# A change to a kernel

A Trainium2 kernel in Tile. Each change is traced through the code before it is run; then its result is given, and at the end why.

## The inputs

From the reference program:

~~~python
D_MODEL = 1024
BATCH = 1
SEQ = 512
DEPTH = 2
GRID_W = 64
CTX_LEN = 256
HEAD_DIM = 64
ROPE_BASE = 10000.0
NEG_INF = -1e30
EPS = 1e-6
POOL_WINDOWS = (2, 4, 8, 16)
POOL_GROUPS = 4
POOL_GROUP_DIM = 64
POOL_W = POOL_GROUPS * POOL_GROUP_DIM
NA_HEADS = 4
NA_ROWS = 8
NA_COLS = 16
NA_W = NA_HEADS * HEAD_DIM
SWA_HEADS = 4
SWA_KV_HEADS = 2
SWA_WINDOW = 128
SWA_BLOCK = 128
MLA_HEADS = 4
MLA_Q_RANK = 256
MLA_KV_RANK = 128
MLA_NOPE = 64
MLA_ROPE = 32
MLA_V = 64
MLA_Q_BLOCK = 128
MLA_SCALE = (MLA_NOPE + MLA_ROPE) ** -0.5
N_BRANCH = 4
BRANCH_W = 256
FFN_HIDDEN = -(-8 * D_MODEL // (3 * 256)) * 256
OFF_NA_K = 0
OFF_NA_V = OFF_NA_K + NA_W
OFF_SWA_K = OFF_NA_V + NA_W
OFF_SWA_V = OFF_SWA_K + SWA_KV_HEADS * HEAD_DIM
OFF_MLA_CKV = OFF_SWA_V + SWA_KV_HEADS * HEAD_DIM
OFF_MLA_KR = OFF_MLA_CKV + MLA_KV_RANK
KV_COLS = OFF_MLA_KR + MLA_ROPE
OFF_NA_Q = KV_COLS
OFF_SWA_Q = OFF_NA_Q + NA_W
OFF_MLA_CQ = OFF_SWA_Q + SWA_HEADS * HEAD_DIM
F32 = jnp.float32
def setup_inputs(seed: int = 0) -> dict:
    key = jax.random.key(seed)
    ks = jax.random.split(key, 24)
    D = D_MODEL
    L = DEPTH
    def nrm(k, shape, s):
        return jax.random.normal(k, shape, F32) * s
    return {
        "x": nrm(ks[0], (BATCH, SEQ, D), 1.0),
        "c": nrm(ks[1], (BATCH, D), 1.0),
        "ctx": nrm(ks[2], (BATCH, CTX_LEN, D), 1.0),
        "c_ctx": nrm(ks[3], (D,), 1.0),
        "ada_w": nrm(ks[4], (L, D, 6 * D), D ** -0.5),
        "ada_b": nrm(ks[5], (L, 6 * D), 0.01),
        "norm1_g": 1.0 + nrm(ks[6], (L, D), 0.1),
        "norm2_g": 1.0 + nrm(ks[7], (L, D), 0.1),
        "w_in": nrm(ks[8], (L, D, IN_COLS), D ** -0.5),
        "pool_w": nrm(ks[9], (L, POOL_GROUPS, POOL_GROUP_DIM, POOL_GROUP_DIM), POOL_GROUP_DIM ** -0.5),
        "pool_scale": 1.0 + nrm(ks[10], (L, POOL_W), 0.1),
        "na_rpb": nrm(ks[11], (L, NA_HEADS, 2 * NA_ROWS - 1, 2 * NA_COLS - 1), 0.1),
        "swa_sink": nrm(ks[12], (L, SWA_HEADS), 0.5),
        "mla_q_norm": 1.0 + nrm(ks[13], (L, MLA_Q_RANK), 0.1),
        "mla_kv_norm": 1.0 + nrm(ks[14], (L, MLA_KV_RANK), 0.1),
        "mla_w_uq": nrm(ks[15], (L, MLA_Q_RANK, MLA_HEADS * (MLA_NOPE + MLA_ROPE)), MLA_Q_RANK ** -0.5),
        "mla_w_uk": nrm(ks[16], (L, MLA_KV_RANK, MLA_HEADS, MLA_NOPE), MLA_KV_RANK ** -0.5),
        "mla_w_uv": nrm(ks[17], (L, MLA_KV_RANK, MLA_HEADS, MLA_V), MLA_KV_RANK ** -0.5),
        "w_branch": nrm(ks[18], (L, N_BRANCH, BRANCH_W, D), BRANCH_W ** -0.5),
        "w_out": nrm(ks[19], (L, D, D), D ** -0.5),
        "ffn_w1": nrm(ks[20], (L, D, FFN_HIDDEN), D ** -0.5),
        "ffn_w3": nrm(ks[21], (L, D, FFN_HIDDEN), D ** -0.5),
        "ffn_w2": nrm(ks[22], (L, FFN_HIDDEN, D), FFN_HIDDEN ** -0.5),
        "final_norm_g": 1.0 + nrm(ks[23], (D,), 0.1),
    }
def setup_inputs(seed=0):
    import zlib
    import numpy as np
    out = dict(_drawn_inputs(seed))
    spreads = {}
    factors = {'ada_b': 2.736, 'na_rpb': 8.0, 'swa_sink': 8.0, 'mla_q_norm': 8.0, 'mla_kv_norm': 3.281}
    for name, (base, spread) in spreads.items():
        noise = np.random.default_rng([zlib.crc32(name.encode()), seed]).standard_normal(out[name].shape)
        drawn = base * np.exp(spread * noise) if base else spread * noise
        out[name] = jnp.asarray(drawn.astype(out[name].dtype))
    for name, factor in factors.items():
        out[name] = (out[name] * factor).astype(out[name].dtype)
    return out
~~~

## The kernel

This version passes the check below. Parts that the changes do not touch are left out, as marked.

~~~python
from collections import deque
from contextlib import ExitStack
import numpy as np
import concourse.bass as bass
import concourse.tile as tile
from concourse import mybir
from concourse.masks import make_identity
from concourse._compat import with_exitstack
F32 = mybir.dt.float32
F32R = mybir.dt.float32r
I32 = mybir.dt.int32
AF = mybir.ActivationFunctionType
# ... lines 13 to 16 left out
D = 1024
NX = 512
NC_ = 256
NT = NX + NC_
KD = D // 128
# ... lines 22 to 24 left out
GRID_W = 64
PADW = 47
MLA_SCALE = 96 ** -0.5
EPS = 1e-6
O_NA_K, O_NA_V, O_SWA_K, O_SWA_V, O_CKV, O_KR = 0, 256, 512, 640, 768, 896
O_NA_Q, O_SWA_Q, O_CQ, O_POOL, O_GATE = 928, 1184, 1440, 1696, 1952
PL = (0, NX)
PC = (NX, NT)
class Stream:
    def __init__(self):
        self.jobs, self.gen, self.job, self.late = deque(), None, None, []
    def add(self, run, load=None):
        job = {"run": run, "load": load, "w": None, "done": False}
        self.jobs.append(job)
        return job
# ... lines 40 to 42 left out
    def defer(self, us, fn, key=None):
        self.late.append([us, fn, key])
    def need(self, *keys):
        while any(e[2] in keys for e in self.late):
            e = next(e for e in self.late if e[2] in keys)
            self.late.remove(e)
            e[1]()
# ... lines 50 to 71 left out
    def until(self, job, late=True):
        while not job["done"]:
            self.step()
        if late:
            self.flush()
# ... lines 77 to 90 left out
def kernel_body(ctx: ExitStack, tc: tile.TileContext, a: dict, out: bass.AP):
    nc = tc.nc
    cp = ctx.enter_context(tc.tile_pool(name="cp", bufs=1))
    hp = ctx.enter_context(tc.tile_pool(name="hp", bufs=1))
    xp = ctx.enter_context(tc.tile_pool(name="xp", bufs=1))
    wp = ctx.enter_context(tc.tile_pool(name="wp", bufs=1))
    rp = ctx.enter_context(tc.tile_pool(name="rp", bufs=1))
    tp = ctx.enter_context(tc.tile_pool(name="tp", bufs=1))
    pp = ctx.enter_context(tc.tile_pool(name="pp", bufs=1, space=PSUM))
    dp = ctx.enter_context(tc.tile_pool(name="dp", bufs=1, space=DRAM))
    ctx.enter_context(tc.manual_schedule(engines={mybir.EngineType.SP}))
    RBUFS = {"q": 4, "k": 4, "v": 4, "y": 8, "c": 7}
    def big(tag, shape, dtype, name):
        return rp.tile(shape, dtype, tag=tag, name=name, bufs=RBUFS[tag])
    def tmp(shape, dtype, name):
        return tp.tile(shape, dtype, tag="t", name=name, bufs=7)
    def psum(tag, name, n=512):
        return pp.tile([128, 512], F32, tag=tag, name=name, bufs={"mm": 3, "sc": 2, "tr": 2, "pv": 1}[tag])[:, :n]
    def act_copy(o, i, scale=1.0):
        nc.scalar.activation(out=o, in_=i, func=AF.Copy, scale=scale)
    def sub_hi(o, i, hi):
        nc.vector.tensor_tensor(out=o, in0=i, in1=hi.bitcast(F32), op=ALU.subtract)
    def mm3(ps, ah, al, bh, bl, start, stop):
        nc.tensor.matmul(ps, ah, bh, start=start, stop=False)
        nc.tensor.matmul(ps, ah, bl, start=False, stop=False)
        nc.tensor.matmul(ps, al, bh, start=False, stop=stop)
    def split_w(raw, shape, name, tiles=None):
        hi, lo = tiles or (wp.tile(shape, F32R, tag="w" + t, name=name + t, bufs=4) for t in ("hi", "lo"))
        act_copy(hi, raw)
        cur["lo"].tensor_tensor(out=lo, in0=raw, in1=hi.bitcast(F32), op=ALU.subtract)
        return hi, lo
    def load_w(src, shape, name, tiles=None):
        raw = wp.tile(shape, F32, tag="wraw", name=name + "r", bufs=3)
        nc.sync.dma_start(raw, src)
        return split_w(raw, shape, name, tiles)
    def slab(w, c0, name, r0=0, kn=KD, keep=None):
        out = []
        for k in range(0, kn, 4):
            n = min(4, kn - k)
            src = w[r0 + 128 * k:r0 + 128 * (k + n), c0:c0 + 128].rearrange("(k p) c -> p k c", p=128)
            tiles = [big(keep, [128, n, 128], F32R, name + t) for t in ("hi", "lo")] if keep else None
# ... lines 132 to 136 left out
    st = Stream()
    cur = {"side": 0, "lo": nc.gpsimd, "wants": (1.0, 1.5, 1.0, 1.0)}
    def mm_piece(ps, w, h, piece):
        kn = w[-1][2] + w[-1][3]
        s0, s1 = piece
        for hi, lo, k0, n in w:
            for j in range(n):
                hh, hl = h[k0 + j]
                mm3(ps, hi[:, j, :], lo[:, j, :], hh[:, s0:s1], hl[:, s0:s1], k0 + j == 0, k0 + j == kn - 1)
            ada_run(cur["side"])
            yield n * 3 * (s1 - s0) / 2400
    def feat_job(w, c0, name, pieces, post):
        def run(ws):
            for p in pieces:
                ps = psum("mm", "ps_" + name, p[1] - p[0])
                yield from mm_piece(ps, ws, cur["h"], p)
                post(ps, p)
        return st.add(run, lambda: slab(w, c0, name))
    ident = cp.tile([128, 128], F32, name="ident")
    make_identity(nc, ident)
# ... lines 157 to 187 stand in the diff
        ps = psum("sc", "ps_c", 16)
# ... lines 189 to 226 stand in the diff
            yield
            if k == KD - 1:
                row = tmp([4, 512], F32, "adar")
                act_copy(row, ps[0:4, :])
                yield
                ps2 = psum("tr", "ps_adat", 16)
                for j in range(4):
# ... lines 234 to 241 stand in the diff
            if next(ada, 0) == 0:
                return
    def newton(src, n, mean):
        v, y, t = (cp.tile([128, 8], F32, tag=f"nw{c}", name=f"nw{c}", bufs=2)[:, :n] for c in "vyt")
        V = nc.vector
        V.tensor_scalar(out=v, in0=src, scalar1=mean, scalar2=EPS, op0=ALU.mult, op1=ALU.add)
        V.tensor_scalar(out=t.bitcast(I32), in0=v.bitcast(I32), scalar1=1, scalar2=None, op0=ALU.logical_shift_right)
        V.tensor_scalar(out=y.bitcast(I32), in0=t.bitcast(I32), scalar1=-1, scalar2=0x5F3759DF, op0=ALU.mult, op1=ALU.add)
        for _ in range(3):
            V.scalar_tensor_tensor(out=t, in0=y, scalar=-0.5, in1=v, op0=ALU.mult, op1=ALU.mult)
            V.tensor_tensor(out=t, in0=t, in1=y, op=ALU.mult)
            V.scalar_tensor_tensor(out=y, in0=t, scalar=1.5, in1=y, op0=ALU.add, op1=ALU.mult)
        return y
    def square_add(acc, src, first):
        if first:
            nc.scalar.activation(out=acc, in_=src, func=AF.Square)
        else:
            sq = tmp([128, src.shape[1]], F32, "nsq")
# ... lines 260 to 263 left out
        ps = psum("tr", "ps_ssq", 2 * nt)
# ... lines 265 to 272 left out
        ps = psum("sc", "ps_rstd", n)
        nc.tensor.matmul(ps, ones, dg, start=True, stop=True)
        return ps
    class Norm:
# ... lines 277 to 287 left out
        def apply(self, piece):
            s0, s1 = piece
            n, cond = s1 - s0, 0 if s0 < NX else 1
            rstd = rstd_rows(self.dg[piece], n)
            for k in range(KD):
                sh, sc = (mods[self.l][:, b + k, cond:cond + 1] for b in self.b)
                t = tmp([128, n], F32, "nh")
                nc.vector.scalar_tensor_tensor(out=t, in0=cur["x"][k][:, s0:s1], scalar=sc, in1=rstd, op0=ALU.mult, op1=ALU.mult)
                hh, hl = (t_[:, s0:s1] for t_ in cur["h"][k])
                nc.scalar.activation(out=hh, in_=t, func=AF.Identity, bias=sh)
                nc.vector.scalar_tensor_tensor(out=hl, in0=t, scalar=sh, in1=hh.bitcast(F32), op0=ALU.add, op1=ALU.subtract)
    def new_h():
        return [(hp.tile([128, NT], F32R, name=f"hh{k}", tag=f"hh{k}"), hp.tile([128, NT], F32R, name=f"hl{k}", tag=f"hl{k}"))
                for k in range(KD)]
    def new_x(name, n):
        return [xp.tile([128, n], F32, name=f"{name}{k}", tag=f"x{k}") for k in range(KD)]
    def x_half(t, j):
        rows = a["x"][0, 128 * t:128 * t + 128] if t < 4 else a["ctx"][0, 128 * (t - 4):128 * (t - 3)]
        return rows[:, 512 * j:512 * j + 512]
    def transposed(tiles, k, piece, name):
        s0, s1 = piece
        ps = psum("mm", name, s1 - s0)
# ... lines 310 to 336 stand in the diff
    for t in range(6):
# ... lines 338 to 367 stand in the diff
        w_in = a["w_in"][l]
        pieces = (PL,) if last else (PL, PC)
        split = ((0, 256), (256, 512)) if last else (PL, PC)
        TQ = NX if last else NT
# ... lines 372 to 378 stand in the diff
        def tm_jobs():
            ps = []
            def load(k):
                raw = wp.tile([128, 416], F32, tag="wraw", name="tmr", bufs=3)
                for o, c0, n in ((0, O_NA_V, 256), (256, O_SWA_V, 128), (384, O_KR, 32)):
                    nc.sync.dma_start(raw[:, o:o + n], w_in[128 * k:128 * k + 128, c0:c0 + n])
# ... lines 385 to 391 stand in the diff
                    mm3(ps[t], hh[:, c], hl[:, c], w[0], w[1], k == 0, k == KD - 1)
                yield 18 * 416 / 2400
                if k == KD - 1:
                    for t in range(6):
                        v = tmp([128, 416], F32, "tmv")
# ... lines 397 to 405 stand in the diff
            def halves():
                for e in range(2):
                    v = big("v", [128, 6, 128], F32R, "v")
                    act_copy(v[:, :, 0:64], raw[:, :, e, :])
                    sub_hi(v[:, :, 64:128], raw[:, :, e, :], v[:, :, 0:64])
                    vs.append(v)
            def load():
                src_fn(raw.rearrange("p t h d -> p t (h d)"))
                st.defer(6.0, halves, key)
            st.defer(wait, load, key)
            return vs
        def na_v(pr, wait):
            def src(flat):
                lat = vst[0:NX, 128 * pr:128 * pr + 128].rearrange("(r c) d -> c r d", c=GRID_W)
                for i in range(3):
                    nc.scalar.dma_start(flat[:, i, :], lat[8 + 16 * i:24 + 16 * i])
                nc.scalar.dma_start(flat[0:64, 3, :], lat[0:8])
                nc.scalar.dma_start(flat[64:128, 3, :], lat[56:64])
                nc.scalar.dma_start(flat[:, 4:6, :], vst[NX:NT, 128 * pr:128 * pr + 128].rearrange("(t p) d -> p t d", p=128))
            return load_v(src, wait, f"nav{pr}")
        def swa_v():
            return load_v(lambda flat: nc.scalar.dma_start(flat, vst[:, 256:384].rearrange("(t p) d -> p t d", p=128)), 0.0, "swv")
        def pool_job(i, ys):
# ... lines 429 to 434 stand in the diff
                        nc.sync.dma_start(wr[64 * g:64 * g + 64, 64 * g:64 * g + 64], a["pool_w"][l, 2 * i + g])
                    w_.extend(cp.tile([128, 128], F32R, tag="pw" + t, name="pw" + t) for t in "hl")
                    act_copy(w_[0], wr)
                    sub_hi(w_[1], wr, w_[0])
                return w_
            def post(ps, piece):
                s0, s1 = piece
                n = s1 - s0
                if s0 == 0:
                    y.extend(pair("y", TQ, "yp"))
                    ys.append(y)
                b0 = big("v", [128, 528], F32, "pb")
                nc.vector.memset(b0[:, 0:8], 0.0)
                nc.vector.memset(b0[:, n + 8:n + 16], 0.0)
                act_copy(b0[:, 8:n + 8], ps)
                prev, lo, hi, both = b0, 1, n + 16, (1, 3)[i]
                for j in range((2, 4)[i]):
                    dst = big("k", [128, 528], F32, "pb")
                    rows = slice(0, 128) if j < both else slice(64, 128)
                    if j == 0:
                        x0, x1 = prev[:, 0:hi - 1], prev[:, 1:hi]
                    else:
                        q = 1 << (j - 1)
                        lo, hi = lo + q, hi - q
                        x0, x1 = prev[rows, lo - q:hi - q], prev[rows, lo + q:hi + q]
                    nc.vector.tensor_tensor(out=dst[rows, lo:hi], in0=x0, in1=x1, op=ALU.add)
                    if j >= both:
                        nc.vector.tensor_copy(dst[0:64, 8:n + 8], prev[0:64, 8:n + 8])
                    prev = dst
                m = big("v", [128, n], F32, "pm")
                u = b0[:, 8:n + 8]
                nc.vector.scalar_tensor_tensor(out=m, in0=prev[:, 8:n + 8], scalar=pedge[:, i, 16:17], in1=u, op0=ALU.mult, op1=ALU.subtract)
                for e, c0 in ((0, 0), (8, n - 8)):
                    c = slice(c0, c0 + 8)
                    nc.vector.tensor_tensor(out=m[:, c], in0=prev[:, c0 + 8:c0 + 16], in1=pedge[:, i, e:e + 8], op=ALU.mult)
                    nc.vector.tensor_tensor(out=m[:, c], in0=m[:, c], in1=u[:, c], op=ALU.subtract)
                mhi, mlo = y[0][:, s0:s1], y[1][:, s0:s1]
                def halves():
# ... lines 473 to 486 stand in the diff
                return (slab(w_in, O_GATE + D * i + 128 * m, "gate"),
# ... lines 488 to 494 stand in the diff
                    merged[m] = xp.tile([128, TQ], F32, tag=f"x{m}", name="mg")
                if i == 3:
                    mh[m] = pair("qkvc"[m // 2], TQ, "mh")
                for s0, s1 in pieces:
                    n = s1 - s0
                    pg = psum("mm", "ps_gate", n)
                    yield from mm_piece(pg, w[0], cur["h"], (s0, s1))
                    py = psum("mm", "ps_y", n)
                    for k in range(2):
                        mm3(py, w[1][0][:, k, :], w[1][1][:, k, :], y[k][0][:, s0:s1], y[k][1][:, s0:s1], k == 0, k == 1)
                    t = tmp([128, n], F32, "gt")
                    nc.scalar.activation(out=t, in_=pg, func=AF.Tanh, scale=0.5)
# ... lines 507 to 517 left out
        def stat(name):
            return cp.tile([128, 1], F32, tag=name, name=name, bufs=4)
        def p_tile():
            return rp.tile([128, NT], F32, tag="p", name="p", bufs=3)
        def neg(mx, scale=-1.0):
# ... lines 523 to 530 left out
        def attend(heads):
            def turn(ps, ch, res):
                jobs, where = [], []
# ... lines 534 to 538 left out
                for g0 in range(0, len(jobs), 4):
                    grp = jobs[g0:g0 + 4]
                    n = 128 * len(grp)
                    tr = psum("tr", "tr", n)
                    for j, (qi, c0) in enumerate(grp):
                        nc.tensor.transpose(tr[:, 128 * j:128 * j + 128], ps[qi][0][:, c0:c0 + 128], ident)
                    ph, pl = (rp.tile([128, 512], F32R, tag=t, name=t, bufs=3)[:, :n] for t in ("ph", "pl"))
# ... lines 546 to 550 left out
            def product(ch, where, probs, out):
                acc = psum("pv", "pv", 256)
                i, nmm = 0, 2 * len(ch)
                for (v, rows, uses), s in zip(ch, where):
                    q0, nq, c = uses[0][0], len(uses), 128 * (s % 4)
# ... lines 556 to 648 left out
        def na_q_job(pr):
            q = []
            def post(ps, piece):
                if not q:
                    q.extend(new_q())
                split_q(ps, piece, q, True)
            return feat_job(w_in, O_NA_Q + 128 * pr, "naq", pieces, post), q
# ... lines 656 to 670 left out
            def add():
                for v, (j0, nj) in enumerate(((8, 24), (0, 32), (0, 24))):
                    nc.vector.tensor_tensor(out=bt[:, v, :nj, :], in0=raw[:, :, j0:j0 + nj].rearrange("p r j -> p j r"),
                                            in1=nam[:, v, :nj, :], op=ALU.add)
# ... lines 675 to 744 left out
        def swa_heads(g, kd, kl, q, v, y):
            def tile_p(e, b):
                sink = sinkb[:, l, 2 * g + e:2 * g + e + 1]
                b0, b1 = max(b - 1, 0), min(b + 1, 3)
# ... lines 749 to 780 left out
        def slab_uq(pr):
            raw = wp.tile([128, 2, 2, 96], F32, tag="wraw", name="uqr", bufs=3)
# ... lines 783 to 790 left out
        def rope_keys():
            krt = tmp([128, 2, 4, 16], F32, "krt")
            nc.sync.dma_start(krt, a["k_kr"])
            t1, t2 = (tmp([128, 4, 16], F32, "krx") for _ in range(2))
            x1, x2 = kr[:, 0:4, 0:16], kr[:, 0:4, 16:32]
            cs, sn = krt[:, 0], krt[:, 1]
            nc.vector.tensor_tensor(out=t1, in0=x1, in1=sn, op=ALU.mult)
            nc.vector.tensor_tensor(out=t2, in0=x2, in1=sn, op=ALU.mult)
            nc.vector.tensor_tensor(out=x1, in0=x1, in1=cs, op=ALU.mult)
            nc.vector.tensor_tensor(out=x1, in0=x1, in1=t2, op=ALU.subtract)
            nc.vector.tensor_tensor(out=x2, in0=x2, in1=cs, op=ALU.mult)
            nc.vector.tensor_tensor(out=x2, in0=x2, in1=t1, op=ALU.add)
        def rope_rows_job(kt):
            def run(_):
                kt.extend([new_k(2), new_k(2)])
                for s0, s1 in (PL, PC):
                    ps = psum("mm", "ps_kr", s1 - s0)
                    for i in range(s0 // 128, s1 // 128):
                        nc.tensor.transpose(ps[0:32, 128 * i - s0:128 * i - s0 + 128], kr[:, i, :], ident)
                    for e in range(2):
                        act_copy(kt[e][0][64:96, s0:s1], ps[0:32])
                    for e in range(2):
# ... lines 813 to 819 stand in the diff
                    box.extend(dst())
                s0, s1 = piece
                n = s1 - s0
                hi, lo = (t[:, s0:s1] for t in box[i])
                act_copy(hi, ps)
                sub_hi(lo, ps, hi)
                if i == 0:
                    acc_[piece] = tmp([128, n], F32, "nacc")
                acc = acc_[piece]
                square_add(acc, ps, i == 0)
                if i < len(box) - 1:
                    return
                def stats():
                    dg = rstd_diag(acc, n, 1.0 / (128 * len(box)))
                    def rest():
                        rstd = rstd_rows(dg, n)
                        for j, b in enumerate(box):
# ... lines 837 to 843 stand in the diff
                st.defer(2.0, stats)
            jobs = [feat_job(w_in, c0 + 128 * i, name, pieces_, lambda ps, p, i=i: keep(i, ps, p)) for i in range((1, 2)[name == "cq"])]
            return jobs[-1], box
        def mla_q_job(pr, tab, cq):
            qs = []
            def run(wq):
                for e in range(2):
                    q = new_q()
                    qs.append(q)
                    for s0, s1 in pieces:
                        n = s1 - s0
                        ps = psum("mm", "ps_uq", n)
                        for k in range(2):
                            mm3(ps, wq[0][:, k, e, :], wq[1][:, k, e, :], cq[k][0][:, s0:s1], cq[k][1][:, s0:s1], k == 0, k == 1)
                        src = ps[0:96]
                        if s0 == 0:
                            f, t = tmp([128, 512], F32, "qf"), tmp([128, 512], F32, "qt")
                            nc.vector.tensor_tensor(out=f[0:96], in0=ps[0:96], in1=tab[0:96], op=ALU.mult)
                            nc.vector.tensor_tensor(out=t[64:96], in0=ps[96:128], in1=tab[96:128], op=ALU.mult)
                            nc.vector.tensor_tensor(out=f[64:96], in0=f[64:96], in1=t[64:96], op=ALU.add)
                            src = f[0:96]
                        act_copy(q[0][0:96, s0:s1], src)
                        sub_hi(q[1][0:96, s0:s1], src, q[0][0:96, s0:s1])
                        yield 6 * n / 2400
            return st.add(run, lambda: slab_uq(pr)), qs
        def mla_k_job(pr, ck, kt):
            def run(wk):
                for s0, s1 in (PL, PC):
                    ps = psum("mm", "ps_uk", s1 - s0)
                    mm3(ps, wk[0], wk[1], ck[0][:, s0:s1], ck[1][:, s0:s1], True, True)
                    for e in range(2):
                        r = slice(64 * e, 64 * e + 64)
                        act_copy(kt[e][0][0:64, s0:s1], ps[r])
                        sub_hi(kt[e][1][0:64, s0:s1], ps[r], kt[e][0][0:64, s0:s1])
                    yield 3 * (s1 - s0) / 2400
            return st.add(run, lambda: load_w(a["mla_w_uk"][l].rearrange("c h d -> c (h d)")[:, 128 * pr:128 * pr + 128], [128, 128], "uk"))
        def mla_v_job(ck, vs):
            def run(wv):
                vs.extend(big("v", [128, 6, 128], F32R, "v") for _ in range(4))
                for t0 in range(0, 6, 2):
                    ps = psum("mm", "ps_uv").rearrange("p (t c) -> p t c", t=2)
                    for t in range(2):
                        c = slice(128 * (t0 + t), 128 * (t0 + t) + 128)
                        mm3(ps[:, t, :], ck[0][:, c], ck[1][:, c], wv[0], wv[1], True, True)
                    for e in range(4):
                        act_copy(vs[e][:, t0:t0 + 2, 0:64], ps[:, :, 64 * e:64 * e + 64])
                    for e in range(4):
                        sub_hi(vs[e][:, t0:t0 + 2, 64:128], ps[:, :, 64 * e:64 * e + 64], vs[e][:, t0:t0 + 2, 0:64])
                    yield 6 * 256 / 2400
            return st.add(run, lambda: load_w(a["mla_w_uv"][l].rearrange("c h d -> c (h d)"), [128, 256], "uv"))
        def mla_heads(qs, kt, v, y):
# ... lines 895 to 897 left out
            def tile_p(e, b):
# ... lines 899 to 909 left out
                nc.scalar.activation(out=p[:, NX:NT], in_=sx, func=AF.Exp, bias=nm, scale=MLA_SCALE, accum_out=s2)
                nc.vector.tensor_tensor(out=s1, in0=s1, in1=s2, op=ALU.add)
                normalise(p, NT, s1)
# ... lines 913 to 916 left out
            heads = []
            for half in range(2):
                heads += two_heads(y, lambda e: of(e, half), nat_view(256 * half))
            if not last:
                heads += two_heads(y, lambda e: ctx_att(lambda ps, i: qk3(ps, e, NX + 128 * i, NX, NC_), v[e], None, MLA_SCALE), nat_view(NX))
            return heads
        def mix():
# ... lines 924 to 946 stand in the diff
            for m in range(4):
                g = gate_job(0, y_pool, m)
            st.need("bias0", "nav0")
            st.drive(attend(na_heads(k0, q0, v0, bias[0:2], y_na[0])))
            jk, k1 = na_k_job(1)
            tab = [big("c", [128, 512 + 128 * i], F32, "tab") for i in range(2)]
            nc.sync.dma_start(tab[0], a["k_rope"][:, 0, :])
            nc.sync.dma_start(tab[1][:, 0:512], a["k_rope"][:, 1, :])
            nc.sync.dma_start(tab[1][:, 512:640], a["k_swap"])
            tab = [tab[0], tab[1][:, 0:512], tab[1][:, 512:640]]
            vs = swa_v()
# ... lines 958 to 964 stand in the diff
            st.drive(attend(na_heads(k1, q1, v1, bias[2:4], y_na[1])))
# ... lines 966 to 972 stand in the diff
                gate_job(1, y_na, m)
            st.need("swv")
            heads = [h for g, q in enumerate((qs0, qs1)) for h in swa_heads(g, ks[g], ks[2 + g], q, vs[g], y_swa[g])]
            st.drive(attend(heads))
            kt, vm = [], []
            rope_rows_job(kt)
            mtab = big("c", [128, 512], F32, "mtab")
            nc.sync.dma_start(mtab, a["k_mrope"])
            mla_v_job(ck[0], vm)
            gate_job(1, y_na, 6)
            mla_k_job(0, ck[0], kt)
            _, qm = mla_q_job(0, mtab, cq)
            st.until(gate_job(1, y_na, 7))
            y_mla = [pair("y", TQ, "ym") for _ in range(2)]
# ... lines 987 to 990 left out
            _, qm = mla_q_job(1, mtab, cq)
# ... lines 992 to 1039 left out
        def project_jobs(w, name, h_, b, new_norm, first, rest, r0=0, kn=KD):
# ... lines 1041 to 1056 left out
            def run(m, w_):
                late = new_norm and rest and m >= 4
                if late:
                    kept[m] = w_
                yield from go(m, w_, (first,) if late else (first, *rest))
# ... lines 1062 to 1075 left out
        _, nm2 = project_jobs(a["w_out"][l], "wo", mh, 16, lambda: Norm(l, 2, TQ), split[0], split[1:])
# ... lines 1077 to 1084 left out
        def first_ffn_job(g):
            def run(w):
                g.append(pair("q", TQ, "g"))
                for i, p in enumerate(split):
                    ps = []
                    for j in range(2):
                        ps.append(psum("mm", "ps_w13", p[1] - p[0]))
                        yield from mm_piece(ps[j], w[j], cur["h"], p)
                        if i == 0:
                            (nm2[0].stats, nm2[0].apply)[j](split[1])
                    swiglu(g[0], *ps, p)
# ... lines 1096 to 1111 left out
        for part in PARTS:
# ... lines 1113 to 1120 left out
            if end:
                make = (lambda: Norm(1, 0, NX)) if last else (lambda: Norm(1, 1, NT))
            j, nm = project_jobs(a["ffn_w2"][l], "w2", g, 40, make, PL, pieces[1:], 128 * hc0, part)
            hc0 += part
        st.until(j)
        norm = nm[0]
        if not last:
            ada_run(1000)
            cur["side"] = 0
# ... lines 1130 to 1145 stand in the diff
            o = tmp([128, 512], F32, "o")
            ps = psum("mm", "ps_o")
            for k in range(4):
                nc.tensor.transpose(ps[:, 128 * k:128 * k + 128], xs[4 * j + k][:, 128 * t:128 * t + 128], ident)
            nc.vector.tensor_copy(o, ps)
            nc.sync.dma_start(out[0, 128 * t:128 * t + 128, 512 * j:512 * j + 512], o)
_INS = ["x", "c", "ctx", "c_ctx", "ada_w", "ada_b", "norm1_g", "norm2_g", "w_in", "pool_w", "pool_scale", "na_rpb", "swa_sink",
        "mla_q_norm", "mla_kv_norm", "mla_w_uq", "mla_w_uk", "mla_w_uv", "w_branch", "w_out", "ffn_w1", "ffn_w3", "ffn_w2",
        "final_norm_g"]
_OUTS = [((1, 512, 1024), "float32")]
def _angles(n, dim):
# ... lines 1157 to 1159 left out
    row, col = (t // GRID_W).astype(np.float32), (t % GRID_W).astype(np.float32)
    ang = np.concatenate([row[:, None] * inv, col[:, None] * inv], axis=-1).astype(np.float64)
    return np.cos(ang).astype(np.float32), np.sin(ang).astype(np.float32)
def _constants():
# ... lines 1164 to 1173 left out
    cr, sr = _angles(NX, 32)
# ... lines 1175 to 1182 left out
    for v, (blk, first, nj) in enumerate(((0, 0, 24), (1, 8, 32), (3, 40, 24))):
        cq = 16 * blk + c16
        lo = np.clip(cq - 8, 0, 48)
# ... lines 1186 to 1189 left out
    q, kk = np.arange(128)[:, None], np.arange(128)[None]
# ... lines 1191 to 1203 left out
def kernel(**inputs):
# ... lines 1205 to 1215 left out
    for i, (shape, dtype) in enumerate(_OUTS):
        outs.append(nc.dram_tensor(f"out_{i}_dram", shape, mybir.dt.from_np(np.dtype(dtype)), kind="ExternalOutput").ap())
# ... lines 1218 to 1221 left out
~~~

## The check

Each version is built for the chip and then run in the instruction-level simulator with its race detector on. The run must end, and the outputs must be finite and agree with the reference within bounds. A version can fail by a data race, a semaphore race, a deadlock, NaN or inf, wrong values, a read of memory that it has not written, or a refusal by the build. The simulator fills memory that was never written with NaN and refuses most reads of bytes that still belong to an earlier tile. Tile gives a tile its slot at its first write; tiles of one tag take their slots in the order in which the code first writes them, while other ready work may be reordered; a deadlock over slots is found when the kernel is built.

## Change 1, to the kernel above

~~~diff
--- before.py
+++ after.py
@@ -157,31 +157,42 @@
     ones = cp.tile([128, 128], F32, name="ones")
     nc.vector.memset(ones, 1.0)
     swm = cp.tile([128, 384], F32, name="swm")
-    nc.sync.dma_start(swm, a["k_swmask"])
     pedge = cp.tile([128, 2, 17], F32, name="pedge")
-    nc.sync.dma_start(pedge, a["k_pool"])
-    cols, mods = [], []
-    for l in range(2):
-        cols.append(cp.tile([128, 72], F32, name=f"cols{l}"))
-        mods.append(cp.tile([128, 48, 2], F32, name=f"mod{l}"))
     sinkb = cp.tile([128, 2, 4], F32, name="sinkb")
-    nc.sync.dma_start(sinkb, a["swa_sink"].rearrange("(o l) h -> o l h", o=1).broadcast_to([128, 2, 4]))
+    cols = cp.tile([128, 128], F32, name="cols")
+    cols2 = cp.tile([128, 18], F32, name="cols2")
+    mods = [cp.tile([128, 48, 2], F32, name=f"mod{l}") for l in range(2)]
     csp = cp.tile([128, KD, 4], F32R, name="csp")
-    cs32 = cp.tile([128, KD, 2], F32, name="cs32")
-    C_AB, C_N1, C_N2, C_PS, C_QN, C_KV = 0, 48, 56, 64, 66, 68
-    def load_cols(l):
-        rows = tmp([72, 128], F32, "rows")
-        for src, o, n in (("ada_b", C_AB, 48), ("norm1_g", C_N1, 8), ("norm2_g", C_N2, 8), ("pool_scale", C_PS, 2),
-                          ("mla_q_norm", C_QN, 2), ("mla_kv_norm", C_KV, 1)):
-            nc.scalar.dma_start(rows[o:o + n, :], a[src][l].rearrange("(r c) -> r c", c=128))
-        ps = psum("sc", "ps_rows", 69)
-        nc.tensor.transpose(ps, rows[:69, :], ident[:69, :69])
-        nc.vector.tensor_copy(cols[l][:, :69], ps)
-    def silu_c():
+    def c_ada(l, b):
+        return cols[:, 48 * l + b:48 * l + b + 4]
+    def c_norm(which, l, m):
+        c0 = 96 + 16 * which + 8 * l + m
+        return cols[:, c0:c0 + 4]
+    def c_pool(l, i):
+        return cols2[:, 2 * l + i:2 * l + i + 1]
+    def c_rms(l, n, i):
+        c0 = 4 + 2 * l + i if n == 2 else 8 + l
+        return cols2[:, c0:c0 + 1]
+    def rows_of(src):
+        return src.rearrange("l (r c) -> (l r) c", c=128)
+    def load_c():
         cr = tmp([8, 2, 128], F32, "cr")
-        ct = tmp([8, 2, 128], F32, "ct")
         nc.sync.dma_start(cr[:, 0, :], a["c"].rearrange("o (r c) -> (o r) c", c=128))
         nc.sync.dma_start(cr[:, 1, :], a["c_ctx"].rearrange("(r c) -> r c", c=128))
+        return cr
+    def load_rows(parts):
+        rows = tmp([128, 128], F32, "rows")
+        n = 0
+        for src in parts:
+            nc.sync.dma_start(rows[n:n + src.shape[0], :], src)
+            n += src.shape[0]
+        return rows, n
+    def turn_rows(rows, n, dst):
+        ps = psum("sc", "ps_rows", n)
+        nc.tensor.transpose(ps, rows[:n, :], ident[:n, :n])
+        nc.vector.tensor_copy(dst, ps)
+    def silu_c(cr):
+        ct = tmp([8, 2, 128], F32, "ct")
         nc.scalar.activation(out=ct, in_=cr, func=AF.Tanh, scale=0.5)
         nc.vector.scalar_tensor_tensor(out=ct, in0=ct, scalar=1.0, in1=cr, op0=ALU.add, op1=ALU.mult)
         nc.vector.tensor_scalar(out=ct, in0=ct, scalar1=0.5, scalar2=None, op0=ALU.mult)
@@ -189,38 +200,45 @@
         for j in range(2):
             nc.tensor.transpose(ps[:, 8 * j:8 * j + 8], ct[:, j, :], ident[:8, :8])
         src = ps.rearrange("p (j k) -> p k j", j=2)
-        nc.vector.tensor_copy(cs32, src)
         act_copy(csp[:, :, 0:2], src)
         sub_hi(csp[:, :, 2:4], src, csp[:, :, 0:2])
-    def ada_cols(l, b, src):
-        v = mods[l][:, b, :]
-        nc.vector.tensor_scalar(out=v, in0=src, scalar1=cols[l][:, C_AB + b:C_AB + b + 1], scalar2=None, op0=ALU.add)
-        kind, m = divmod(b, KD)
+    def ada_cols(l, b0, src):
+        def wide(v):
+            return v.rearrange("p (b o) -> p b o", o=1).broadcast_to([128, 4, 2])
+        v = mods[l][:, b0:b0 + 4, :]
+        nc.vector.tensor_tensor(out=v, in0=src, in1=wide(c_ada(l, b0)), op=ALU.add)
+        kind, m = divmod(b0, KD)
         if kind in (1, 4):
-            c0 = (C_N1 if kind == 1 else C_N2) + m
-            nc.vector.tensor_scalar(out=v, in0=v, scalar1=1.0, scalar2=cols[l][:, c0:c0 + 1], op0=ALU.add, op1=ALU.mult)
+            nc.vector.scalar_tensor_tensor(out=v, in0=v, scalar=1.0, in1=wide(c_norm(kind // 4, l, m)), op0=ALU.add, op1=ALU.mult)
         elif kind in (2, 5):
             nc.vector.tensor_scalar(out=v, in0=v, scalar1=0.5, scalar2=None, op0=ALU.mult)
+    ada0 = []
+    def ada_w(l, b0, k):
+        return a["ada_w"][l][128 * k:128 * k + 128, 128 * b0:128 * b0 + 512]
     def ada_all():
-        groups = [(0, b) for b in range(16, 48, 4)] + [(1, b) for b in range(0, 48, 4)]
+        groups = [(0, b) for b in (0, 8, 4, 12, *range(16, 48, 4))] + [(1, b) for b in range(0, 48, 4)]
         steps = [(l, b0, k) for l, b0 in groups for k in range(KD)]
         w = {}
         def prepare(i):
             if i >= len(steps):
                 return
             l, b0, k = steps[i]
-            raw = rp.tile([128, 512], F32, tag="p", name="adaraw", bufs=3)
-            nc.sync.dma_start(raw, a["ada_w"][l][128 * k:128 * k + 128, 128 * b0:128 * b0 + 512])
+            if i < len(ada0):
+                raw = ada0[i]
+            else:
+                raw = rp.tile([128, 512], F32, tag="p", name="adaraw", bufs=3)
+                nc.sync.dma_start(raw, ada_w(l, b0, k))
             w[i] = [rp.tile([128, 512], F32R, tag=t, name="ada" + t, bufs=3) for t in ("ph", "pl")]
             act_copy(w[i][0], raw)
-            sub_hi(w[i][1], raw, w[i][0])
+            eng = nc.gpsimd if i < len(ada0) and i % 3 == 1 else nc.vector
+            eng.tensor_tensor(out=w[i][1], in0=raw, in1=w[i][0].bitcast(F32), op=ALU.subtract)
         prepare(0)
         prepare(1)
         yield
         for i, (l, b0, k) in enumerate(steps):
             prepare(i + 2)
             if k == 0:
-                ps = psum("pv", "ps_ada")
+                ps = psum("tr" if i < len(ada0) else "pv", "ps_ada")
             wh, wl = w.pop(i)
             nc.tensor.matmul(ps[0:4, :], csp[:, k, :], wh, start=(k == 0), stop=False)
             nc.tensor.matmul(ps[0:4, :], csp[:, k, :], wl, start=False, stop=(k == KD - 1))
@@ -234,8 +252,7 @@
                     nc.tensor.transpose(ps2[:, 4 * j:4 * j + 4], row[:, 128 * j:128 * j + 128], ident[:4, :4])
                 red = cp.tile([128, 4, 2], F32, tag="adared", name="adared", bufs=1)
                 nc.vector.tensor_reduce(out=red, in_=ps2.rearrange("p (j s c) -> p j c s", s=2, c=2), axis=AX.X, op=ALU.add)
-                for j in range(4):
-                    ada_cols(l, b0 + j, red[:, j, :])
+                ada_cols(l, b0, red)
     ada = ada_all()
     def ada_run(n):
         for _ in range(n):
@@ -310,27 +327,35 @@
         for t in range(s0 // 128, s1 // 128):
             nc.tensor.transpose(ps[:, 128 * t - s0:128 * t - s0 + 128], tiles[t][:, 128 * k:128 * k + 128], ident)
         return ps
-    h = cur["h"] = new_h()
-    silu_c()
+    cur["h"] = new_h()
+    cr = load_c()
+    rows = load_rows([rows_of(a[n]) for n in ("ada_b", "norm1_g", "norm2_g")])
     xt = []
     for t in range(6):
         xt.append([big("y" if t < 4 else "c", [128, 512], F32, "xt") for _ in range(2)])
         for j in range(2):
             nc.sync.dma_start(xt[t][j], x_half(t, j))
-    ada0 = []
     for g in range(2):
         for j in range(2):
-            for kk in range(KD):
-                raw = big(("q", "k", "v")[kk % 3], [128, 512], F32, "ada0")
-                nc.sync.dma_start(raw, a["ada_w"][0][128 * kk:128 * kk + 128, 1024 * j + 512 * g:1024 * j + 512 * g + 512])
+            for k in range(KD):
+                raw = big("qkv"[k % 3], [128, 512], F32, "ada0")
+                nc.sync.dma_start(raw, ada_w(0, 8 * j + 4 * g, k))
                 ada0.append(raw)
-    for l in range(2):
-        load_cols(l)
+    nc.sync.dma_start(swm, a["k_swmask"])
+    nc.sync.dma_start(pedge, a["k_pool"])
+    nc.sync.dma_start(sinkb, a["swa_sink"].rearrange("(o l) h -> o l h", o=1).broadcast_to([128, 2, 4]))
+    silu_c(cr)
+    turn_rows(*rows, cols)
     ssq = cp.tile([128, 12], F32, tag="ssq", name="ssq")
     for t in range(6):
         for j in range(2):
             sq = tmp([128, 512], F32, "sq")
-            nc.scalar.activation(out=sq, in_=xt[t][j], func=AF.Square, accum_out=ssq[:, 2 * t + j:2 * t + j + 1])
+            col = ssq[:, 2 * t + j:2 * t + j + 1]
+            if j == 0:
+                nc.scalar.activation(out=sq, in_=xt[t][j], func=AF.Square, accum_out=col)
+            else:
+                nc.vector.tensor_tensor_reduce(out=sq, in0=xt[t][j], in1=xt[t][j], scale=1.0, scalar=0.0, op0=ALU.mult,
+                                               op1=ALU.add, accum_out=col)
     ssum = cp.tile([128, 6], F32, tag="ssum", name="ssum")
     nc.vector.tensor_reduce(out=ssum, in_=ssq.rearrange("p (t j) -> p t j", j=2), axis=AX.X, op=ALU.add)
     r = newton(ssum, 6, 1.0 / D)
@@ -338,30 +363,28 @@
         for j in range(2):
             nc.vector.tensor_scalar(out=xt[t][j], in0=xt[t][j], scalar1=r[:, t:t + 1], scalar2=None, op0=ALU.mult)
     xn = new_x("xn", NT)
-    for k in range(KD):
+    def turn_xn(k):
         tiles = [t[k // 4] for t in xt]
         act_copy(xn[k][:, 0:NX], transposed(tiles, k % 4, PL, "ps_xt"))
         nc.vector.tensor_copy(xn[k][:, NX:NT], transposed(tiles, k % 4, PC, "ps_xt"))
-    for g in range(2):
-        ps2 = psum("tr", "ps_ada0t", 16)
-        for j in range(2):
-            ps = psum("sc", "ps_ada0")
-            for kk in range(KD):
-                nc.tensor.matmul(ps[0:2, :], cs32[:, kk, :], ada0[16 * g + 8 * j + kk], start=(kk == 0), stop=(kk == KD - 1))
-            row = tmp([2, 512], F32, "ada0r")
-            act_copy(row, ps[0:2, :])
-            for b in range(4):
-                nc.tensor.transpose(ps2[:, 8 * j + 2 * b:8 * j + 2 * b + 2], row[:, 128 * b:128 * b + 128], ident[:2, :2])
-        for b in range(4):
-            for j in range(2):
-                ada_cols(0, 8 * j + 4 * g + b, ps2[:, 8 * j + 2 * b:8 * j + 2 * b + 2])
-            k = 4 * g + b
-            for c, (s0, s1) in enumerate((PL, PC)):
-                t = tmp([128, s1 - s0], F32, "nh")
-                nc.vector.tensor_scalar(out=t, in0=xn[k][:, s0:s1], scalar1=mods[0][:, 8 + k, c:c + 1],
-                                        scalar2=mods[0][:, k, c:c + 1], op0=ALU.mult, op1=ALU.add)
-                act_copy(h[k][0][:, s0:s1], t)
-                sub_hi(h[k][1][:, s0:s1], t, h[k][0][:, s0:s1])
+    def start_h(k):
+        for c, (s0, s1) in enumerate((PL, PC)):
+            t = tmp([128, s1 - s0], F32, "nh")
+            nc.vector.tensor_scalar(out=t, in0=xn[k][:, s0:s1], scalar1=mods[0][:, 8 + k, c:c + 1],
+                                    scalar2=mods[0][:, k, c:c + 1], op0=ALU.mult, op1=ALU.add)
+            hi, lo = (t_[:, s0:s1] for t_ in cur["h"][k])
+            act_copy(hi, t)
+            sub_hi(lo, t, hi)
+    ada_run(10)
+    for k in range(KD):
+        turn_xn(k)
+        ada_run(1)
+    ada_run(1)
+    for k in range(4):
+        start_h(k)
+    rows2 = load_rows([rows_of(a[n]) for n in ("pool_scale", "mla_q_norm", "mla_kv_norm")]
+                      + [a["final_norm_g"].rearrange("(r c) -> r c", c=128)])
+    turn_rows(*rows2, cols2)
     norm = None
     for l in range(2):
         last = l == 1
@@ -372,7 +395,6 @@
         vst = dp.tile([NT, 384], F32, name=f"vst{l}")
         merged = [None] * KD
         mh = [None] * KD
-        col = cols[l]
         def pair(tag, n, name):
             return [big(tag, [128, n], F32R, name + t) for t in "hl"]
         kr = cp.tile([128, 6, 32], F32, name="kr", tag="kr")
@@ -385,7 +407,7 @@
                 return split_w(raw, [128, 416], "tm")
             def run(k, w):
                 if k == 0:
-                    ps.extend(psum(("mm", "mm", "mm", "sc", "sc", "tr")[t], "ps_tm", 416) for t in range(6))
+                    ps.extend(psum(("mm", "mm", "mm", "sc", "sc", "tr" if last else "pv")[t], "ps_tm", 416) for t in range(6))
                 hh, hl = cur["h"][k]
                 for t in range(6):
                     c = slice(128 * t, 128 * t + 128)
@@ -397,9 +419,7 @@
                         act_copy(v, ps[t])
                         nc.vector.tensor_copy(kr[:, t, :], v[:, 384:416])
                         nc.scalar.dma_start(vst[128 * t:128 * t + 128, :], v[:, 0:384])
-            for k in range(KD):
-                j = st.add(lambda w, k=k: run(k, w), lambda k=k: load(k))
-            return j
+            return [st.add(lambda w, k=k: run(k, w), lambda k=k: load(k)) for k in range(KD)]
         def load_v(src_fn, wait, key):
             raw = big("c", [128, 6, 2, 64], F32, "vraw")
             vs = []
@@ -429,6 +449,8 @@
             y, w_ = [], []
             def weights():
                 if not w_:
+                    if i == 1:
+                        st.need("pool0")
                     wr = tmp([128, 128], F32, "pwr")
                     nc.vector.memset(wr, 0.0)
                     for g in range(2):
@@ -473,14 +495,14 @@
                     w = weights()
                     act_copy(mhi, m)
                     sub_hi(mlo, m, mhi)
-                    st.defer(5.0, lambda: project_(w), "pool")
+                    st.defer(5.0, lambda: project_(w), f"pool{i}")
                 def project_(w):
                     ps2 = psum("pv", "ps_pw", n)
                     mm3(ps2, w[0], w[1], mhi, mlo, True, True)
-                    sc = col[:, C_PS + i:C_PS + i + 1]
+                    sc = c_pool(l, i)
                     nc.scalar.activation(out=mhi, in_=ps2, func=AF.Copy, scale=sc)
                     nc.vector.scalar_tensor_tensor(out=mlo, in0=ps2, scalar=sc, in1=mhi.bitcast(F32), op0=ALU.mult, op1=ALU.subtract)
-                st.defer(10.0, halves, "pool")
+                st.defer(10.0, halves, f"pool{i}")
             return feat_job(w_in, O_POOL + 128 * i, "pool", pieces, post)
         def gate_job(i, y, m, before=None):
             def load():
@@ -488,7 +510,7 @@
                         block(a["w_branch"][l, i][:, 128 * m:128 * m + 128].rearrange("(k p) c -> p k c", p=128), [128, 2, 128], "wb"))
             def run(w):
                 if i == 0 and m == 0:
-                    st.need("pool")
+                    st.need("pool0", "pool1")
                 if before:
                     before(m)
                 if i == 0:
@@ -813,7 +835,7 @@
                         sub_hi(kt[e][1][64:96, s0:s1], ps[0:32], kt[e][0][64:96, s0:s1])
                     yield (s1 - s0) / 1200
             return st.add(run)
-        def rms_jobs(c0, g0, dst, pieces_, name):
+        def rms_jobs(c0, dst, pieces_, name):
             box, acc_ = [], {}
             def keep(i, ps, piece):
                 if not box:
@@ -837,7 +859,7 @@
                             hi, lo = (t[:, s0:s1] for t in b)
                             f = tmp([128, n], F32, "cf")
                             nc.vector.tensor_tensor(out=f, in0=hi.bitcast(F32), in1=lo.bitcast(F32), op=ALU.add)
-                            nc.vector.scalar_tensor_tensor(out=f, in0=f, scalar=col[:, g0 + j:g0 + j + 1], in1=rstd, op0=ALU.mult, op1=ALU.mult)
+                            nc.vector.scalar_tensor_tensor(out=f, in0=f, scalar=c_rms(l, len(box), j), in1=rstd, op0=ALU.mult, op1=ALU.mult)
                             act_copy(hi, f)
                             sub_hi(lo, f, hi)
                     st.defer(2.5, rest)
@@ -924,23 +946,39 @@
             nam = big("c", [128, 3, 32, 8], F32, "nam")
             nc.sync.dma_start(nam, a["k_namask"])
             y_pool = []
-            pool = [pool_job(i, y_pool) for i in range(2)]
-            jq0, q0 = na_q_job(0)
-            st.until(pool[0], False)
-            if norm:
+            bias, v = [], []
+            def after_tm():
+                v.extend((na_v(0, 0.0), na_v(1, 20.0)))
+                rope_keys()
+                cur["lo"] = nc.gpsimd
+            cur["lo"] = nc.vector
+            if not last:
+                tm = tm_jobs()
+                for k in range(4):
+                    st.until(tm[k], False)
+                    ada_run(5 if k < 2 else 4)
+                ada_run(1)
+                for k in range(4, KD):
+                    start_h(k)
+                jobs = [pool_job(i, y_pool) for i in range(2)]
+                jq0, q0 = na_q_job(0)
+                st.until(tm[-1], False)
+                after_tm()
+                st.until(jobs[1], False)
+            else:
+                jobs = [pool_job(i, y_pool) for i in range(2)]
+                jq0, q0 = na_q_job(0)
+                st.until(jobs[0], False)
                 norm.stats(PC)
-            st.until(pool[1], False)
-            if norm:
+                st.until(jobs[1], False)
                 norm.apply(PC)
-            cur["lo"] = nc.vector
-            tm = tm_jobs()
+                tm = tm_jobs()
+                st.until(tm[-1], False)
+                after_tm()
             jk, k0 = na_k_job(0)
             bias = [na_bias(e, nam) for e in range(2)]
-            st.until(tm, False)
-            cur["lo"] = nc.gpsimd
-            v0, v1 = na_v(0, 0.0), na_v(1, 20.0)
-            rope_keys()
             st.until(jk, False)
+            v0, v1 = v
             bias += [na_bias(2 + e, nam) for e in range(2)]
             jq1, q1 = na_q_job(1)
             y_na = [pair("y", TQ, "yn") for _ in range(2)]
@@ -958,7 +996,7 @@
             g = gate_job(0, y_pool, 4)
             st.until(g)
             _, qs0 = swa_q_job(0, tab)
-            jc, ck = rms_jobs(O_CKV, C_KV, lambda: [pair("c", NT, "ck")], (PL, PC), "ckv")
+            jc, ck = rms_jobs(O_CKV, lambda: [pair("c", NT, "ck")], (PL, PC), "ckv")
             for m in range(5, KD):
                 g = gate_job(0, y_pool, m)
             st.need("bias1", "nav1")
@@ -966,7 +1004,7 @@
             st.until(g)
             jk, ks = swa_k_job(tab)
             jq, qs1 = swa_q_job(1, tab)
-            jc, cq = rms_jobs(O_CQ, C_QN, lambda: [pair("c", TQ, "cq") for _ in range(2)], pieces, "cq")
+            jc, cq = rms_jobs(O_CQ, lambda: [pair("c", TQ, "cq") for _ in range(2)], pieces, "cq")
             st.until(jq)
             y_swa = [pair("y", TQ, "ys") for _ in range(2)]
             for m in range(6):
@@ -1130,16 +1168,10 @@
             xst = dp.tile([KD, 128, NX], F32, name="xst")
             for k in range(KD):
                 nc.scalar.dma_start(xst[k], cur["x"][k][:, 0:NX])
-    fr = tmp([8, 128], F32, "fr")
-    nc.sync.dma_start(fr, a["final_norm_g"].rearrange("(r c) -> r c", c=128))
-    ps = psum("mm", "ps_f", 8)
-    nc.tensor.transpose(ps, fr, ident[:8, :8])
-    fng = cp.tile([128, KD], F32, name="fng")
-    nc.vector.tensor_copy(fng, ps)
     xs = cur["x"]
     rstd = rstd_rows(rstd_diag(norm.acc, NX, 1.0 / D), NX)
     for k in range(KD):
-        nc.vector.scalar_tensor_tensor(out=xs[k][:, 0:NX], in0=xs[k][:, 0:NX], scalar=fng[:, k:k + 1], in1=rstd,
+        nc.vector.scalar_tensor_tensor(out=xs[k][:, 0:NX], in0=xs[k][:, 0:NX], scalar=cols2[:, 10 + k:11 + k], in1=rstd,
                                        op0=ALU.mult, op1=ALU.mult)
     for t in range(4):
         for j in range(2):
~~~

### Trace

1. The diff in order.
 - Constants: `cols` becomes one [128,128] tile, `cols2` is a new [128,18] tile, `cs32` goes, three `nc.sync` constant loads move later, and `load_c`, `load_rows`, `turn_rows` appear (tag `t`, PSUM `sc`).
 - `ada_cols` handles four blocks at once with a broadcast operand. `ada_all` puts groups (0,0), (0,8), (0,4), (0,12) first and reads `ada0` for 32 steps, with PSUM tag `tr`.
 - Start-up: `ada0` loads into q/k/v, half of the squares on VectorE, then `turn_xn`, `start_h` and counted `ada_run` calls.
 - `tm_jobs` uses `pv` in layer 0 and returns a list. Pool keys become `pool0`/`pool1`. `rms_jobs` loses `g0`.
 - `mix` reorders the jobs. The tail takes the final gain from `cols2`.

2. Column indices. `ada_b` gives 2·48 = 96 rows and each norm gives 16, for 128 in all. `c_norm(kind // 4, ...)` starts at 96 for kind 1 and 112 for kind 4; with l=1, m=4 it ends at 112+8+4+3 = 127. In `cols2`, the pool takes 0..3, q norm 4..7, kv norm 8..9 and the final gain 10..17. All of these agree with the row order in `load_rows`.

3. Group shapes. `b0` is a multiple of 4 and a kind spans 8 blocks, so no group straddles kinds. `red` is [128,4,2], `v` is [128,4,2], and `wide` repeats [128,4] over the last dim. The shapes match, and all operands are in SBUF.

4. Order of `ada0`. The load loop with g, j gives `8 * j + 4 * g` = 0, 8, 4, 12, the same as the first four groups, with eight k each. Hence `ada0[i]` belongs to `steps[i]`. The list has 32 entries before the first `next`, since the generator body starts only in `ada_run(10)`.

5. Slots of `ada0`. Per group, q takes k=0,3,6, tag k takes 1,4,7 and v takes 2,5, each tag having 4 slots. Do the later SP loads block something needed to free the slots? The releases come from `prepare`, which needs ph/pl slots. Those free at matmuls that need `csp`, from `cr`, loaded first on SP. `cols` comes from `rows`, loaded second. Nothing here waits for a later SP load, so the chain moves.

6. The split on GpSimd in `prepare` reads `raw` and `w[i][0]` and writes `w[i][1]`, all SBUF, so the Trainium skill's PSUM page (GpSimd cannot touch PSUM) is not violated.

7. PSUM `tr` has two slots. A group's `ps_ada` and its `ps2` use both; the row copy frees the first before the next group's first matmul. No cycle.

8. Next question: does `start_h(k)` read finished modulation? It reads `mods[0][:, 8 + k, c:c + 1]` and `mods[0][:, k, c:c + 1]`. For k = 0..3 that needs groups (0,0) and (0,8). Yields in the generator: one after `prepare(1)`, one after each step's matmuls, and one after `act_copy(row, ps[0:4, :])` when k is 7. The transposes, reduction and `ada_cols` come after that last yield.

9. Counting resumptions.
 - Call 1: `prepare(0)`, `prepare(1)`.
 - Calls 2 to 9: steps 0 to 7.
 - Call 10: row copy of group (0,0). `ada_run(10)` ends here.
 - Call 11 (k=0 of the `turn_xn` loop): `ada_cols(0, 0, red)`, then step 8.
 - Call 14: step 11.
 - Call 18 (k=7): step 15, the last matmul pair of group (0,8).
 - Call 19 (the lone `ada_run(1)`): row copy of group (0,8), then the yield.
 `ada_cols(0, 8, red)` would run in call 20.

10. Could another call come in between? `ada_run` does exactly n `next` calls, since a bare `yield` returns None, which is not 0. `mm_piece` also calls it, but no job has run yet, and `turn_xn` calls only `transposed` and copies. The next lines are `for k in range(4): start_h(k)`. So at that point `mods[0]` holds blocks 0..3 only; blocks 8..11 have no write.

11. Could Tile order the read after the later write? Tile takes dependencies from the order in which instructions are traced, so the later `ada_cols(0, 8, ...)` write becomes a write after this read and must wait for it. The `tensor_scalar` in `start_h(0)` takes its `scalar1` from `mods[0][:, 8, 0:1]`, bytes of a `cp` tile with its own name that no instruction has written. On every schedule it reads unwritten memory, filled with NaN in the simulator.

12. The second half, as a cross-check of the count. In `mix`, calls 5+5+4+4 = 18 bring the total to 37, and `ada_run(1)` makes 38. Group (0,4) finishes in call 29 and (0,12) in call 38. So `start_h(4..7)` does find its blocks; the shortfall is one call in the first half only.

13. Call 38 also begins step 32, whose `ps_ada` is tag `pv`, held by the sixth `ps_tm` until `tm[7]`. Do the remaining `tm` jobs depend on it? They need `h[4..7]`, from blocks finished in call 29 and earlier in the same call, and weights; the matmul waiting for `pv` can be passed by other ready work on TensorE. It does not close a cycle as printed.

14. Remaining places. `pool1` weights call `st.need("pool0")`, which drains that key's entries, including the `project_` entry added meanwhile. `after_tm` fills `v` before `v0, v1 = v`. `cols2` is written before any pool or rms use.

15. Forecast: the fault met first is the read in `start_h(0)` of modulation blocks 8..11 that call 20 would write, certain on every schedule. The `pv` wait of step 13 is only a possibility. NaN further on would be its consequence, so the failure should show as a read of unwritten memory.

Verdict before the run: it reads memory that it has not written, or goes out of bounds (chance of passing: 4 in 100).

### Result

The version deadlocked.

~~~text
DeadlockException: Deadlock detected!
Tile pwh_1282 (needed by I-1284, InstActivation from kernel.py::110) is waiting for a slot of tag 'pwh' (without tag= or offset=, a tile's tag is its name) of pool 'cp' (bufs=1); all of that tag's slots are held by pwh_1153.
Tile ps_pw_1229 (needed by I-1230, InstMatmult from kernel.py::114) is waiting for a slot of tag 'pv' of pool 'pp' (bufs=1); all of that tag's slots are held by ps_ada_781.
Tile gatehi_1825 (needed by I-1827, InstActivation from kernel.py::110) is waiting for a slot of tag 'whi' of pool 'wp' (bufs=4); all of that tag's slots are held by gatehi_1422, gatehi_1428, gatehi_1601, gatehi_1607.
Tile gater_2020 (needed by I-2021, InstDMACopy from kernel.py::124) is waiting for a slot of tag 'wraw' of pool 'wp' (bufs=3); all of that tag's slots are held by gater_1823, gater_1829, wbr_1837.
Tile wbhi_1835 (needed by I-1839, InstActivation from kernel.py::110) is waiting for a slot of tag 'wbhi' (without tag= or offset=, a tile's tag is its name) of pool 'wp' (bufs=2); all of that tag's slots are held by wbhi_1432, wbhi_1611.
Tile ph_1666 (needed by I-1668, InstActivation from kernel.py::110) is waiting for a slot of tag 'ph' (without tag= or offset=, a tile's tag is its name) of pool 'rp' (bufs=3); all of that tag's slots are held by ph_1510, ph_1519, ph_1657.
Tile tr_1783 (needed by I-1784, InstMatmult from kernel.py::566) is waiting for a slot of tag 'tr' (without tag= or offset=, a tile's tag is its name) of pool 'pp' (bufs=2); all of that tag's slots are held by tr_1661, tr_1762.
Tile p_1797 (needed by I-1800, InstCustomDveAnt from kernel.py::709) is waiting for a slot of tag 'p' (without tag= or offset=, a tile's tag is its name) of pool 'rp' (bufs=3); all of that tag's slots are held by p_1636, p_1687, p_1733.
[cut]
~~~

## Trying a fix

`ps_pw_1229` waits for the only `pv` slot, held by `ps_ada_781`. Only steps from 32 on take `pv`, so call 38, the `ada_run(1)` in `mix`, wrote it: after `ada_cols(0, 12, red)` it falls into step 32. The row copy that frees it follows step 39, whose calls likely come after the attention. The later `ada` halves then queue behind attention's `ph` tiles (1510, 1519 and 1657 held), whose products queue behind `ps_pw_1229`: a cycle. The other printed waits follow from it; the message is cut. Step 13 saw the wait but not the cycle. A repair can stop after group four and also prepare nothing from steps 32 and 33, which would hold two of three `ph` slots. Steps 9 and 10's missing call needs curing too.

~~~diff
--- before.py
+++ after.py
@@ -237,5 +237,6 @@
         yield
         for i, (l, b0, k) in enumerate(steps):
-            prepare(i + 2)
+            if i + 2 not in (len(ada0), len(ada0) + 1):
+                prepare(i + 2)
             if k == 0:
                 ps = psum("tr" if i < len(ada0) else "pv", "ps_ada")
@@ -254,4 +255,9 @@
                 nc.vector.tensor_reduce(out=red, in_=ps2.rearrange("p (j s c) -> p j c s", s=2, c=2), axis=AX.X, op=ALU.add)
                 ada_cols(l, b0, red)
+                if i + 1 == len(ada0):
+                    yield
+                    prepare(i + 1)
+                    prepare(i + 2)
+                    yield
     ada = ada_all()
     def ada_run(n):
@@ -380,5 +386,5 @@
         turn_xn(k)
         ada_run(1)
-    ada_run(1)
+    ada_run(2)
     for k in range(4):
         start_h(k)
@@ -958,5 +964,4 @@
                     st.until(tm[k], False)
                     ada_run(5 if k < 2 else 4)
-                ada_run(1)
                 for k in range(4, KD):
                     start_h(k)
~~~

Start-up now makes 20 calls, so blocks 8 to 11 are written before `start_h(0)`; 18 more in `mix` make 38, which ends at the new yield with no `pv`, `ph` or `pl` tile open. The next call prepares steps 32 and 33, as the first call did before the change. Step 16 keeps one `tr` slot into `mix`, where `ps_tm` uses `pv`. Left-out scheduling and later slots remain the risk, but the counts make a pass likely. Chance of passing: 77 in 100.

The patched version passed the check.

The pass bears out that the sum left open in `pv` was the fault, and the new `yield` cures it; no chip ran it. The place of the later calls was a guess at left-out lines, and no printed wait names an `ada` half, so that link of the cycle is inferred. That a repair has to skip preparing steps 32 and 33 is unproven, and that gate gives up their early loads. "No `pv`" at call 38 holds for `ada` only: `ps_tm` still has the slot.

## Why change 1 failed

Slots of a tag go to tiles in the order in which the code first writes them, so a tile in a one-buffer tag blocks the tag's later users until its last use can run; that rule is Tile's, applied to the code. Before the change the first modulation was made in `sc` and `tr`, and the printed lines make no counted call before the pool.

The build stops while the instructions are being ordered, so no program exists and nothing reaches a chip.

The trace in hindsight. Step 13 went wrong. It saw that call 38 opens `ps_ada` in `pv`, asked only whether the `tm` jobs depend on it, and ended "It does not close a cycle as printed." It never asked who finishes steps 33 to 39, nor who takes `pv` next. `cur` starts with `"side": 0`, so `ada_run(cur["side"])` in the pool jobs advances nothing unless an unprinted line changes it. The printed `psum("pv", "ps_pw", n)` and `"pv": 1` name the next claimant.

Step 14 checked that `st.need("pool0")` drains its entries in the trace, not that their PSUM slot could be had. Step 15 ranked the cycle as only possible and forecast the unwritten read as the fault met first, which was false: the deadlock came at the build, before any run.

Steps 9 to 11 recount correctly: at call 19 `ada_cols(0, 8, red)` has not run, so `start_h(0)` reads unwritten blocks. That fault is real by the code, but no run showed it, since the build stopped first. The patched version lacks it: `ada_run(2)` makes call 20, which runs that `ada_cols` before `start_h(0)`.

To carry over. When a generator is advanced by counted calls, find what the last call before each other job leaves open: a tile begun in a one-buffer tag must be able to reach its last use without anything that waits for the tag's next user. Tracing its remaining steps, with the copy that frees it, before that user is one simple way; not beginning it yet is another.
